# A change to a kernel

A Trainium2 kernel in raw Bass. Each change is traced through the code before it is run; then its result is given, and at the end why.

## The inputs

From the reference program:

~~~python
D_MODEL = 1024
BATCH = 1
SEQ = 1024
DEPTH = 1
DEC_BATCH = 8
DEC_SEQ = 1
PAST_LEN = 8192
PAGE_SIZE = 128
HEAD_DIM = 64
N_Q_HEADS = 8
N_KV_HEADS = 2
Q_PER_KV = N_Q_HEADS // N_KV_HEADS
ATTN_WIDTH = N_Q_HEADS * HEAD_DIM
KV_WIDTH = N_KV_HEADS * HEAD_DIM
WINDOW = 128
ROPE_THETA = 10000.0
GMLP_WIDTH = D_MODEL - ATTN_WIDTH
GMLP_GROUPS = 8
GMLP_GROUP_DIM = GMLP_WIDTH // GMLP_GROUPS
CHUNK = 128
MIX_WIDTH = ATTN_WIDTH + GMLP_WIDTH
Q_END = ATTN_WIDTH
K_END = Q_END + KV_WIDTH
V_END = K_END + KV_WIDTH
U_END = V_END + GMLP_WIDTH
IN_PROJ_WIDTH = U_END + GMLP_WIDTH
N_GROUPS = 4
EXPERTS_PER_GROUP = 8
N_EXPERTS = N_GROUPS * EXPERTS_PER_GROUP
TOP_K = 2
D_EXPERT = 256
EPS = 1e-6
NEG_INF = -1e30
kernel_name = "hymba_swa_sink_gmlp_hier_moe_step"
_drawn_inputs = setup_inputs
def setup_inputs(seed: int = 0) -> dict:
    key = jax.random.key(seed)
    ks = jax.random.split(key, 24)
    f32 = jnp.float32
    nrm = lambda k, shp, sc: jax.random.normal(k, shp, f32) * sc
    return {
        "x_prompt": nrm(ks[0], (BATCH, SEQ, D_MODEL), 1.0),
        "x_sample": nrm(ks[1], (DEC_BATCH, DEC_SEQ, D_MODEL), 1.0),
        "cache_swa_k": nrm(ks[2], (DEPTH, DEC_BATCH, WINDOW, N_KV_HEADS, HEAD_DIM), 1.0),
        "cache_swa_v": nrm(ks[3], (DEPTH, DEC_BATCH, WINDOW, N_KV_HEADS, HEAD_DIM), 1.0),
        "norm_mix_g": 1.0 + nrm(ks[4], (DEPTH, D_MODEL), 0.02),
        "w_in": nrm(ks[5], (DEPTH, D_MODEL, IN_PROJ_WIDTH), D_MODEL ** -0.5),
        "attn_sinks": nrm(ks[6], (DEPTH, N_Q_HEADS), 0.5),
        "gmlp_ln_g": 1.0 + nrm(ks[7], (DEPTH, GMLP_WIDTH), 0.02),
        "gmlp_ln_b": nrm(ks[8], (DEPTH, GMLP_WIDTH), 0.02),
        "gmlp_w_s": nrm(ks[9], (DEPTH, GMLP_GROUPS, CHUNK, CHUNK), CHUNK ** -0.5),
        "gmlp_b_s": 1.0 + nrm(ks[10], (DEPTH, GMLP_GROUPS, CHUNK), 0.1),
        "w_out": nrm(ks[11], (DEPTH, MIX_WIDTH, D_MODEL), MIX_WIDTH ** -0.5),
        "norm_ffn_g": 1.0 + nrm(ks[12], (DEPTH, D_MODEL), 0.02),
        "router_group_w": nrm(ks[13], (DEPTH, D_MODEL, N_GROUPS), D_MODEL ** -0.5),
        "router_group_b": nrm(ks[14], (DEPTH, N_GROUPS), 0.01),
        "router_expert_w": nrm(ks[15], (DEPTH, D_MODEL, N_GROUPS, EXPERTS_PER_GROUP), D_MODEL ** -0.5),
        "router_expert_b": nrm(ks[16], (DEPTH, N_GROUPS, EXPERTS_PER_GROUP), 0.01),
        "expert_w_gate": nrm(ks[17], (DEPTH, N_EXPERTS, D_MODEL, D_EXPERT), D_MODEL ** -0.5),
        "expert_w_up": nrm(ks[18], (DEPTH, N_EXPERTS, D_MODEL, D_EXPERT), D_MODEL ** -0.5),
        "expert_w_down": nrm(ks[19], (DEPTH, N_EXPERTS, D_EXPERT, D_MODEL), D_EXPERT ** -0.5),
        "final_norm_g": 1.0 + nrm(ks[20], (D_MODEL,), 0.02),
    }
def setup_inputs(seed=0):
    import zlib
    import numpy as np
    out = dict(_drawn_inputs(seed))
    spreads = {}
    factors = {'attn_sinks': 8.0,
     'gmlp_ln_g': 7.819,
     'gmlp_ln_b': 8.267,
     'router_group_b': 12.631,
     'router_expert_b': 3.974,
     'final_norm_g': 8.738,
     'norm_ffn_g': 2.668}
    for name, (base, spread) in spreads.items():
        noise = np.random.default_rng([zlib.crc32(name.encode()), seed]).standard_normal(out[name].shape)
        drawn = base * np.exp(spread * noise) if base else spread * noise
        out[name] = __import__('jax').numpy.asarray(drawn.astype(out[name].dtype))
    for name, factor in factors.items():
        out[name] = (out[name] * factor).astype(out[name].dtype)
    return out
~~~

## The kernel

This version passes the check below. Parts that the changes do not touch are left out, as marked.

~~~python
from contextlib import ExitStack
import concourse.bass as bass
from concourse import mybir
F32 = mybir.dt.float32
F32R = mybir.dt.float32r
BF16 = mybir.dt.bfloat16
I32 = mybir.dt.int32
U32 = mybir.dt.uint32
ALU = mybir.AluOpType
ACT = mybir.ActivationFunctionType
AX = mybir.AxisListType.X
P = 128
D = 1024
DC = D // P
N_PROMPT = 1024
N_SAMPLE = 8
N_TOK = N_PROMPT + N_SAMPLE
T_P = N_PROMPT // P
T = T_P + 1
# ... lines 20 to 28 left out
NGRP = 4
EPG = 8
NE = 32
# ... lines 32 to 34 left out
NEG = -1e30
# ... lines 36 to 47 left out
C_MR = C_MF + 2 * P
C_IO = C_MR + 2 * P
C_TR = C_IO + P
C_PR = C_TR + P
C_SEL = C_PR + 1
C_INV = C_SEL + N_SAMPLE
C_TILE = C_INV + T
C_CS = C_TILE + T
C_END = C_CS + T * HD
class Region:
    def __init__(self, nc, base, start, end):
        self.nc, self.base, self.at, self.end = nc, base, start, end
    def take(self, name, shape, dt):
        n = 1
        for s in shape[1:]:
            n *= s
        size = -(-n * (2 if dt == BF16 else 4) // 32) * 32
        got = self.nc.alloc_sbuf_tensor_at(name, shape, dt, offset=self.base + self.at)
        self.at += size
        assert self.at <= self.end, (name, self.at, self.end)
        return got
class Chain:
    def __init__(self, eng, sem):
        self.eng, self.sem, self.n = eng, sem, 0
# ... lines 72 to 75 left out
def build(nc, x_rows, cache_k, cache_v, mix_g, w_in, sinks_b, sink_rows, ln_g, ln_b, w_s, b_sT, b_s, w_out, ffn_g,
# ... lines 77 to 82 left out
    with ctx:
        def bank(name, n=1):
            return ctx.enter_context(nc.psum_tensor(name, [P, n * 512], F32))
        def sem(name):
            return ctx.enter_context(nc.semaphore(name))
# ... lines 88 to 90 left out
        psO = bank("psO")
        psG = bank("psG")
        base = 16512
# ... lines 94 to 96 left out
        cst = r3.take("cst", [P, C_END], F32)
# ... lines 98 to 149 left out
        wo_hi = q1.take("wo_hi", [P, DC, D], F32R)
        wo_lo = q1.take("wo_lo", [P, DC, D], F32R)
        wo_in = Region(nc, base, q1.at - 4 * DC * D, q1.at).take("wo_in", [P, DC, D], F32)
        x1a = Region(nc, base, 114688, 147456).take("x1a", [P, T_P, D], F32)
        s2 = Region(nc, base, a1, 212800)
        x1b = s2.take("x1b", [P, D], F32)
        at4 = s2.at
        m_t = [s2.take(f"m_t{b}", [P, D], F32) for b in range(2)]
# ... lines 158 to 165 stand in the diff
        w_r = s2.take("w_r", [P, DC, NGRP + NE], F32)
        b_rt = s2.take("b_rt", [P, NGRP + NE], F32)
        logits = s2.take("logits", [P, T, NGRP + NE], F32)
        s3 = Region(nc, base, s2.at, 212800)
        idx_src = s3.take("idx_src", [P, NE], I32)
# ... lines 171 to 189 stand in the diff
        wd_hi = Region(nc, base, 57344, 65536).take("wd_hi", [P, 2, D], F32R)
        for n, at in enumerate([65536, 90112, 0, 24576]):
            e = Region(nc, base, at, at + 24576)
            wg.append(e.take(f"wg{n}", [P, 2, DC, FE], F32))
            wd.append(e.take(f"wd{n}", [P, 2, D], F32))
            wd_lo.append(Region(nc, base, e.at - 8 * D, e.at).take(f"wd_lo{n}", [P, 2, D], F32R))
        s4 = Region(nc, base, at4, at4_end)
        xg = [s4.take(f"xg{b}", [P, D], F32) for b in range(2)]
        xg += [Region(nc, base, at, at + 4 * D).take(f"xg{2 + n}", [P, D], F32) for n, at in enumerate([49152, 53248])]
# ... lines 199 to 205 stand in the diff
        ic_dst = s4b.take("ic_dst", [P, 4], I32)
        s4c = Region(nc, base, at3_end, at3_end + 4 * D + 2 * D)
        xgT = s4c.take("xgT", [P, DC, P], F32)
        hidT_lo = s4c.take("hidT_lo", [P, 2, P], F32R)
        hidT = Region(nc, base, s4c.at - 4 * 2 * P, s4c.at).take("hidT", [P, 2, P], F32)
        s6 = Region(nc, base, at4, at4 + 8 * D)
# ... lines 212 to 214 left out
        s6y = Region(nc, base, 0, 57344)
        yy = [s6y.take(f"yy{b}", [P, 2, D], F32) for b in range(4)]
        ident = cst[:, C_ID:C_ID + P]
        def x1(t):
            if isinstance(t, int) and t == T_P:
                return x1b[:]
            return x1a[:, t, :] if isinstance(t, int) else x1a[:, bass.ds(t, 1), :].squeeze(1)
        def rows(ap, t, n=P):
            return ap[t * P:t * P + n, :] if isinstance(t, int) else ap[bass.ds(t * P, n), :]
        s_settled = sem("s_settled")
        s_cst = sem("s_cst")
        s_small = sem("s_small")
        s_gmix = sem("s_gmix")
        s_ws = sem("s_ws")
        s_kc = sem("s_kc")
# ... lines 230 to 277 left out
        s_sa = sem("s_sa")
# ... lines 279 to 284 left out
        s_op = sem("s_op")
# ... lines 286 to 294 left out
        s_lgo = sem("s_lgo")
        s_rv = sem("s_rv")
        s_ra = sem("s_ra")
        s_rp = sem("s_rp")
        s_idx = sem("s_idx")
        s_wg = [sem(f"s_wg{n}") for n in range(4)]
        s_wd = [sem(f"s_wd{n}") for n in range(4)]
# ... lines 302 to 311 left out
        s_dTh = sem("s_dTh")
        s_dTl = sem("s_dTl")
        s_wdh = sem("s_wdh")
        s_wdl = sem("s_wdl")
        s_dn = sem("s_dn")
# ... lines 317 to 323 left out
        o_oh = sem("o_oh")
        o_tab = sem("o_tab")
# ... lines 326 to 360 left out
        def _(sp):
# ... lines 362 to 364 left out
            def load_wo(n):
                sp.dma_start(wo_raw(n), wo_r[:, 2 * n:2 * n + 2, :]).then_inc(s_wo[n], 16)
# ... lines 367 to 375 stand in the diff
            sp.dma_start(lng[:], ln_g.to_broadcast([P, GW])).then_inc(s_small, 16)
            sp.dma_start(lnb[:], ln_b.to_broadcast([P, GW])).then_inc(s_small, 16)
            sp.dma_start(bsT[:], b_sT).then_inc(s_small, 16)
            sp.dma_start(sinkr[0:64, :], sink_rows).then_inc(s_small, 16)
            with nc.allow_non_contiguous_dma(reason="eight elements"):
                sp.dma_start(w00[0:N_SAMPLE, :], w_s[:, 0:1, 0:1].rearrange("g a b -> (a b) g")
                             .to_broadcast([N_SAMPLE, NG])).then_inc(s_small, 16)
                sp.dma_start(b00[0:N_SAMPLE, :], b_s[:, 0:1].rearrange("g a -> a g")
                             .to_broadcast([N_SAMPLE, NG])).then_inc(s_small, 16)
# ... lines 385 to 418 left out
            sp.dma_start(ffg[:], ffn_g.to_broadcast([P, D])).then_inc(s_p2, 16)
            sp.dma_start(w_r[:, :, 0:NGRP], w_rg.rearrange("(p c) n -> p c n", c=DC)).then_inc(s_p2, 16)
            sp.dma_start(w_r[:, :, NGRP:], w_re.rearrange("(p c) n -> p c n", c=DC)).then_inc(s_p2, 16)
            sp.dma_start(b_rt[:], b_r.to_broadcast([P, NGRP + NE])).then_inc(s_p2, 16)
# ... lines 423 to 426 left out
            def load_gate_up(e, k, done):
                for j, w in enumerate((w_gate, w_up)):
                    src = w[e] if isinstance(e, int) else w[bass.ds(e, 1)].squeeze(0)
                    sp.dma_start(wg[k][:, j], src.rearrange("(p c) f -> p c f", c=DC)).then_inc(done, 16)
            def load_down(e, k, done):
                src = w_down[e] if isinstance(e, int) else w_down[bass.ds(e, 1)].squeeze(0)
                sp.dma_start(wd[k][:], src.rearrange("(p c) n -> p c n", c=2)).then_inc(done, 16)
# ... lines 434 to 459 left out
            sp.wait_ge(s_op, 2 * T)
# ... lines 461 to 464 left out
            def stage4(e, k):
                sp.wait_ge(s_gu, e - 3)
                load_gate_up(e, k, s_wg[k])
                sp.wait_ge(s_dn, e - 3)
# ... lines 469 to 472 left out
            sp.wait_ge(s_dn, NE)
# ... lines 474 to 490 left out
            sp.dma_start(fing[:], fin_g.to_broadcast([P, D])).then_inc(s_fg, 16)
# ... lines 492 to 499 left out
        def _(pe):
# ... lines 501 to 598 left out
            def stage1(t):
                before = not (isinstance(t, int) and t == 0)
# ... lines 601 to 610 left out
                if before:
# ... lines 612 to 616 left out
                if before:
                    pv(t - 1, 1)
                if not sample:
                    t_x(t + 1)
                    scores(t, 0)
            pe.wait_ge(s_cst, 16)
            t_x(0)
            stage1(0)
            stage1(1)
            with pe.Fori(2, T_P - 1) as t:
# ... lines 627 to 641 left out
            def sample_rows():
                pe.wait_ge(s_sv, 2)
                nc.tensor.transpose(psO[0:64, 0:P], sT_s[:].rearrange("p g r -> p (g r)"), ident).then_inc(s_sp, 1)
# ... lines 645 to 665 left out
            def t_m(t, b):
                pe.wait_ge(s_ml[b], (t - b + 2) * 8)
                for k in range(2):
                    if isinstance(t, int) and t == 0:
                        pe.wait_ge(s_pTa if k == 0 else s_kT, 2 * T_P if k == 0 else T)
                    else:
                        pe.wait_ge(s_mh, 2 * t - 1 + k)
                        pe.wait_ge(s_mlo, 2 * t - 1 + k)
                    transposes(lambda j: m_t[b][:, (4 * k + j) * P:(4 * k + j + 1) * P], 4, psT[k]).then_inc(s_mTp, 1)
            def out_half(t, b, h):
# ... lines 676 to 691 left out
                last.then_inc(s_op, 1)
# ... lines 693 to 702 left out
            def route(t):
# ... lines 704 to 707 left out
                else:
                    pe.wait_ge(s_lgo, t)
# ... lines 710 to 713 left out
            def stage2(t, b):
# ... lines 715 to 725 left out
                    sample_out()
# ... lines 727 to 734 stand in the diff
                stage2(t + 1, 0)
            stage2(T_P - 1, 1)
# ... lines 737 to 743 stand in the diff
                last = mm(psZ[0][:, (j + 1) * NE:T * NE].rearrange("p (t e) -> p t e", e=NE), on_bf[:],
                          m_bf[:, j:j + 1, :].to_broadcast([P, T - 1 - j, NE]), start=False, stop=(j == T - 2))
# ... lines 746 to 759 stand in the diff
            def gate_up(z, w, done):
                for c in range(DC):
                    last = nc.tensor.matmul(psZ[z][:], xgT[:, c, :], w[:, :, c, :], start=(c == 0), stop=(c == DC - 1))
                last.then_inc(done, 1)
            def t_hid(done):
                transposes(lambda j: hid[:, j * P:(j + 1) * P], 2, psO).then_inc(done, 1)
            def down(w, done):
                for h in range(2):
                    for c in range(2):
                        last = nc.tensor.matmul(psS[:, h * 512:(h + 1) * 512], hidT[:, c, :],
                                                w[:, c, h * 512:(h + 1) * 512], start=(c == 0), stop=(c == 1))
                last.then_inc(done, 1)
            def down_split(k, done):
                for h in range(2):
                    n = 0
                    for c in range(2):
                        for a, w in ((hidT_hi, wd_hi), (hidT_lo, wd_hi), (hidT_hi, wd_lo[k])):
                            last = nc.tensor.matmul(psS[:, h * 512:(h + 1) * 512], a[:, c, :], w[:, c, h * 512:(h + 1) * 512],
                                                    start=(n == 0), stop=(n == 5))
                            n += 1
                last.then_inc(done, 1)
            def first_g(e, k):
# ... lines 782 to 784 left out
                    pe.wait_ge(s_gTv, e)
# ... lines 786 to 798 stand in the diff
                pe.wait_ge(s_gTv, e + 1)
# ... lines 800 to 818 left out
            pe.wait_ge(s_idx, 1)
# ... lines 820 to 827 stand in the diff
                        t_g(0, o_gTp)
# ... lines 829 to 837 left out
        def _(act):
# ... lines 839 to 846 left out
            def copy(out, in_):
                return nc.scalar.activation(out, in_, ACT.Copy)
            def set_up():
                act.wait_ge(s_tset, 1)
                copy(wsT[:, 0:4, :].rearrange("p g t -> p (g t)"), psT[0][:]).then_inc(s_eset_a, 1)
                act.wait_ge(s_tset, 3)
                copy(kcT[:, 0:4, :].rearrange("p g t -> p (g t)"), psT[0][:]).then_inc(s_eset_a, 1)
# ... lines 854 to 859 left out
            def x_hi(t):
                for b in range(2):
# ... lines 862 to 864 left out
                    copy(xT_hi[:, 4 * b:4 * b + 4, :].rearrange("p c t -> p (c t)"), psT[b][:]).then_inc(s_xh, 1)
            def exps(t, g):
# ... lines 867 to 871 left out
                nc.scalar.activation(st[:, 32 + 4 * g:36 + 4 * g], st[:, 24 + 4 * g:28 + 4 * g], ACT.Exp).then_inc(s_p, 1)
            def p_out(t, g):
# ... lines 874 to 878 left out
                copy(pT[:, 0:4, :].rearrange("p j t -> p (j t)"), psT[0][:]).then_inc(s_pTa, 1)
# ... lines 880 to 887 left out
            def shift(t):
                if isinstance(t, int) and t == 0:
                    act.wait_ge(s_zero, 1)
                else:
                    act.wait_ge(s_pv, 2 * t)
                    copy(v_t[:, 0, :], v_t[:, 1, :]).then_inc(act_step, 1)
                    act.wait_ge(act_step, t)
                act.wait_ge(s_v, t + 1)
                copy(v_t[:, 1, :], v_new[:]).then_inc(s_vs, 1)
# ... lines 897 to 906 left out
            def q_out(t):
# ... lines 908 to 910 left out
                copy(qT[:].rearrange("p c t -> p (c t)"), psG[:]).then_inc(s_qT, 1)
            def stage1(t):
                before = not (isinstance(t, int) and t == 0)
# ... lines 914 to 945 left out
            def sample_exps():
# ... lines 947 to 949 left out
                nc.scalar.activation(st[0:64, 43:44], st[0:64, 41:42], ACT.Exp).then_inc(s_sa, 1)
            def split_out(n):
                act.wait_ge(s_z, 4 * T)
                act.wait_ge(s_wo[n], 16)
                copy(wo_hi[:, 2 * n:2 * n + 2, :], wo_raw(n)).then_inc(s_whi, 1)
            def m_hi(t, b):
                for k in range(2):
                    act.wait_ge(s_mTp, 2 * t + k + 1)
                    if not (isinstance(t, int) and t < 2):
                        act.wait_ge(s_op, 2 * t - 2)
                    copy(mT_hi[b][:, 4 * k:4 * k + 4, :].rearrange("p c t -> p (c t)"), psT[k][:]).then_inc(s_mh, 1)
# ... lines 961 to 966 left out
            def h_out(t):
                act.wait_ge(s_hTp, t + 1)
# ... lines 969 to 979 stand in the diff
            m_hi(0, 0)
# ... lines 981 to 986 left out
                stage2(t + 1, 0)
# ... lines 988 to 997 stand in the diff
                    act.wait_ge(s_gu, e)
                copy(xgT[:, 0:4, :].rearrange("p c t -> p (c t)"), psT[0][:]).then_inc(s_gTa, 1)
# ... lines 1000 to 1004 left out
            def hid_out(e):
# ... lines 1006 to 1012 stand in the diff
                    act.wait_ge(s_dn, e)
                copy(wd_hi[:], wd[k][:]).then_inc(s_wdh, 1)
            def y_out(e, k):
                act.wait_ge(s_dn, e + 1)
                if not (isinstance(e, int) and e < 4):
                    act.wait_ge(s_sc4[k], (e - k) * 4)
                copy(y_t[k][:, 0:512], psS[:, 0:512]).then_inc(s_ya, 1)
            def stage4(e, k):
                b = k % 2
                silu(e, b)
                if not (isinstance(e, int) and e == NE - 1):
                    g_out(e + 1)
# ... lines 1025 to 1031 stand in the diff
            with act.Fori(4, NE - 7, 4) as e:
                for k in range(4):
# ... lines 1034 to 1039 left out
            with act.If(most > SLOTS):
                with act.Fori(0, (N_CHUNK - 1) * NE) as n:
                    act.wait_ge(o_gTp, 2 * n + 1)
                    copy(xgT[:, 0:4, :].rearrange("p c t -> p (c t)"), psT[0][:]).then_inc(o_gTa, 1)
# ... lines 1044 to 1046 left out
                    copy(hidT[:].rearrange("p c t -> p (c t)"), psO[:, 0:256]).then_inc(o_dT, 1)
                    act.wait_ge(o_dn, n + 1)
                    copy(y_t[0][:, 0:512], psS[:, 0:512]).then_inc(o_ya, 1)
# ... lines 1050 to 1064 left out
        def _(dve):
            step = Chain(dve, dve_step)
            tt = nc.vector.tensor_tensor
            ts = nc.vector.tensor_scalar
            stt = nc.vector.scalar_tensor_tensor
            cp = nc.vector.tensor_copy
            nc.vector.memset(kT[:], 0.0)
# ... lines 1072 to 1078 stand in the diff
                dve.wait_ge(s_whi, n + 1)
                for c in range(2):
                    g = 2 * (n % 4) + c
                    last = stt(out=wi_piece(wi_lo, n)[:, c, :], in0=wi_piece(wi_raw, n)[:, c, :], scalar=gmix[:, g:g + 1],
                               in1=wi_piece(wi_hi, n)[:, c, :].bitcast(F32), op0=ALU.mult, op1=ALU.subtract)
                last.then_inc(s_wlo, 1)
            def x_lo(t):
                for b in range(2):
                    dve.wait_ge(s_xh, 2 * t + b + 1)
                    dst = slice(4 * b, 4 * b + 4)
                    tt(xT_lo[:, dst, :].rearrange("p c t -> p (c t)"), psT[b][:],
                       xT_hi[:, dst, :].rearrange("p c t -> p (c t)").bitcast(F32), ALU.subtract).then_inc(s_xl, 1)
# ... lines 1091 to 1125 left out
            def softmax(t, g):
# ... lines 1127 to 1133 left out
                stt(out=s_t[g][:], in0=psS[:].rearrange("p (c s) -> p c s", c=QPK), scalar=SCALE, in1=mask,
                    op0=ALU.mult, op1=ALU.add).then_inc(s_sm, 1)
# ... lines 1136 to 1141 left out
                tt(st[:, 24 + 4 * g:28 + 4 * g], sink, mx, ALU.subtract).then_inc(s_nb, 1)
# ... lines 1143 to 1149 left out
            def att_out(t, g):
# ... lines 1151 to 1156 left out
                tt(mix_t[:, g * w:(g + 1) * w].rearrange("p (c d) -> p c d", c=QPK),
                   psO[:, g * w:(g + 1) * w].rearrange("p (c d) -> p c d", c=QPK),
                   r.unsqueeze(2).to_broadcast([P, QPK, HD]), ALU.mult).then_inc(s_att, 1)
            def gm_out(t):
# ... lines 1161 to 1167 left out
                tt(half, half, u_t[:], ALU.mult).then_inc(s_gmo, 1)
            def norm_v(t):
# ... lines 1170 to 1178 left out
                stt(out=vn_t[:], in0=vn_t[:], scalar=st[:, 6:7], in1=lnb[:], op0=ALU.mult, op1=ALU.add).then_inc(s_vn, 1)
# ... lines 1180 to 1186 left out
            def stage1(t):
                before = not (isinstance(t, int) and t == 0)
                sample = isinstance(t, int) and t == T_P
                if before:
                    softmax(t - 1, 0)
# ... lines 1192 to 1197 stand in the diff
                    p_out(t - 1, 0)
                    softmax(t - 1, 1)
                    att_out(t - 1, 0)
                rope_k(t)
                if before:
# ... lines 1203 to 1240 left out
            def sample_cache_scores():
                dve.wait_ge(s_sp, 1)
                cp(sT_s[:], psS[:].rearrange("p (g r) -> p g r", g=NKV)[:, :, 0:32]).then_inc(s_sv, 1)
# ... lines 1244 to 1253 left out
            def sample_maxima():
# ... lines 1255 to 1261 left out
                tt(st[0:64, 41:42], sinkr[0:64, :], st[0:64, 44:45], ALU.subtract).then_inc(s_sv, 1)
            def sample_weights():
                dve.wait_ge(s_sa, 1)
                step(tt(st[0:64, 45:46], st[0:64, 42:43], st[0:64, 43:44], ALU.add))
                step(nc.vector.reciprocal(st[0:64, 45:46], st[0:64, 45:46]))
                ts(s_s[:, 0:P + 1], s_s[:, 0:P + 1], st[0:64, 45:46], None, ALU.mult).then_inc(s_sv, 1)
                dve.wait_ge(s_sv, 5)
                ts(selp[:], cst[0:64, C_SEL:C_SEL + N_SAMPLE], s_s[:, P:P + 1], None, ALU.mult).then_inc(s_sv, 1)
# ... lines 1270 to 1284 left out
            def split_out(n):
                dve.wait_ge(s_whi, N_WI + n + 1)
# ... lines 1287 to 1292 stand in the diff
                    dst = slice(4 * k, 4 * k + 4)
                    tt(mT_lo[b][:, dst, :].rearrange("p c t -> p (c t)"), psT[k][:],
                       mT_hi[b][:, dst, :].rearrange("p c t -> p (c t)").bitcast(F32), ALU.subtract).then_inc(s_mlo, 1)
            def residual(t, b, h):
                if h == 0:
                    dve.wait_ge(s_xr[b], (t - b + 2) * 8)
                dve.wait_ge(s_op, 2 * t + h + 1)
                part = x1(t)[:, h * 512:(h + 1) * 512]
                tt(part, part, psZ[h][:], ALU.add).then_inc(s_x1, 1)
# ... lines 1302 to 1315 left out
            def logits_out(t):
                dve.wait_ge(s_lg, t + 1)
                dst = logits[:, t, :] if isinstance(t, int) else logits[:, bass.ds(t, 1), :].squeeze(1)
                tt(dst, psG[:, 0:NGRP + NE], b_rt[:], ALU.add).then_inc(s_lgo, 1)
            def stage2(t, b):
                first = isinstance(t, int) and t == 0
                if not (isinstance(t, int) and t == T_P):
# ... lines 1323 to 1328 stand in the diff
                    sample_gmlp()
                residual(t, b, 1)
# ... lines 1331 to 1334 left out
                    dve.wait_ge(s_kvout, 5 * 16)
                else:
# ... lines 1337 to 1344 stand in the diff
            split_out(2)
            split_out(3)
# ... lines 1347 to 1352 left out
            stage2(T_P, 0)
            h_out(T_P)
# ... lines 1355 to 1415 stand in the diff
                ts(tab2[:, 0, :], c, 0.0, OOB, ALU.is_equal, ALU.mult)
                link(stt(out=tab2[:, 1, :], in0=b, scalar=float(P), in1=a, op0=ALU.mult, op1=ALU.add))
                link(stt(out=tab2[:, 2, :], in0=tab2[:, 1, :], scalar=2.0, in1=c, op0=ALU.mult, op1=ALU.add))
                tt(idx_src[:], tab2[:, 1, :], tab2[:, 0, :], ALU.add)
# ... lines 1420 to 1428 stand in the diff
            step(tt(w_of[:, 1, :], w_of[:, 0, :], c9[6][:], ALU.mult))
            dve.wait_ge(s_rp, 2)
# ... lines 1431 to 1450 left out
            def hid_lo(e):
                dve.wait_ge(s_dTh, e + 1)
                tt(hidT_lo[:].rearrange("p c t -> p (c t)"), psO[:, 0:256],
                   hidT_hi[:].rearrange("p c t -> p (c t)").bitcast(F32), ALU.subtract).then_inc(s_dTl, 1)
            def down_lo(e, k):
                dve.wait_ge(s_wd[k], (e - k + 4) * 4)
                dve.wait_ge(s_wdh, e + 1)
                tt(wd_lo[k][:], wd[k][:], wd_hi[:].bitcast(F32), ALU.subtract).then_inc(s_wdl, 1)
            def y_out(e, k):
                dve.wait_ge(s_dn, e + 1)
# ... lines 1461 to 1463 left out
            def stage4(e, k):
# ... lines 1465 to 1468 left out
                into_hid(psZ[b][:, FE:2 * FE]).then_inc(s_hid, 1)
                if not (isinstance(e, int) and e == NE - 1):
# ... lines 1471 to 1480 stand in the diff
            g_out(0)
            src_rows(4, 0)
# ... lines 1483 to 1491 left out
            with dve.If(most > SLOTS):
                link = Chain(dve, o_step)
                with dve.Fori(0, N_CHUNK - 1) as m:
# ... lines 1495 to 1498 left out
                    dve.wait_ge(o_tab, m + 1)
# ... lines 1500 to 1514 left out
            def sum_rows(t):
# ... lines 1516 to 1519 left out
                stt(out=x1(t)[0:n], in0=yy[t % 4][0:n, 1, :], scalar=w_of[0:n, 1, t:t + 1], in1=x1(t)[0:n],
                    op0=ALU.mult, op1=ALU.add).then_inc(s_ysum, 1)
            def scale_rows(t):
# ... lines 1523 to 1526 left out
                stt(out=x1(t)[0:n], in0=x1(t)[0:n], scalar=fst[0:n, t % 2, 2:3], in1=fing[0:n], op0=ALU.mult,
                    op1=ALU.mult).then_inc(s_fo, 1)
# ... lines 1529 to 1534 left out
        def _(pool):
# ... lines 1536 to 1540 left out
            def rsqrt(out, src, tmp, done, n=P, mean=True):
# ... lines 1542 to 1544 left out
                ptt(out, tmp, small[0:n, 1:2], ALU.pow).then_inc(done, 1)
# ... lines 1546 to 1573 left out
            def gather(k, done):
                nc.gpsimd.indirect_dma_start(xg[k][:], None, h_d, bass.IndirectOffsetOnAxis(ic_src[:, k:k + 1].bitcast(U32), 0),
                                             bounds_check=T * P - 1, oob_is_err=False).then_inc(done, 16)
            def scatter(k, done):
                nc.gpsimd.indirect_dma_start(y_d, bass.IndirectOffsetOnAxis(ic_dst[:, k:k + 1].bitcast(U32), 0), y_t[k][:], None,
                                             bounds_check=2 * T * P - 1, oob_is_err=False).then_inc(done, 16)
# ... lines 1580 to 1594 left out
            pool.wait_ge(s_op, 2 * T)
# ... lines 1596 to 1639 left out
def shape_constants():
# ... lines 1641 to 1644 left out
    causal = np.where(r[None, :] <= r[:, None], 0.0, NEG)
    c[:, C_MF:C_MF + P] = NEG
    c[:, C_MF + P:C_MF + 2 * P] = causal
    c[:, C_MR:C_MR + P] = np.where(r[None, :] >= r[:, None], 0.0, NEG)
    c[:, C_MR + P:C_MR + 2 * P] = causal
    c[:, C_IO:C_IO + P] = r[None, :]
    c[:, C_TR:C_TR + P] = r[:, None] < r[None, :]
# ... lines 1652 to 1658 stand in the diff
        pos = (t * P + r if t < T_P else np.full(P, PAST)).astype(np.float32)
# ... lines 1660 to 1663 left out
def kernel(**inputs):
# ... lines 1665 to 1672 left out
    arrays = dict(
# ... lines 1674 to 1694 left out
        consts=shape_constants(),
# ... lines 1696 to 1708 left out
~~~

## The check

Each version is built for the chip and then run in the instruction-level simulator with its race detector on. The run must end, and the outputs must be finite and agree with the reference within bounds. A version can fail by a data race, a semaphore race, a deadlock, NaN or inf, wrong values, a read of memory that it has not written, or a refusal by the build. The simulator fills memory that was never written with NaN and refuses most reads of bytes that still belong to an earlier tile. The race detector takes semaphore waits and drains, with what follows from them, as order. Queue order serves between TensorE's matmuls and transposes, except in the row-tile case below; on another engine it does not order a compute instruction's write after an earlier compute instruction's read, whatever the distance. It also counts as data races, when nothing orders them, two engines on one PSUM bank and 32-partition quadrant, reads included; two matmuls from different row tiles of one tiling mode into one bank and quadrant; and two Pool instructions in which different Q7 cores both read or both write the same 16 partitions, the cores being counted from each operand's start partition. A wait on an engine's compute instruction covers its earlier compute instructions. Most reads of SBUF or PSUM bytes last written under another tensor's name are refused, padding included.

## Change 1, to the kernel above

~~~diff
--- before.py
+++ after.py
@@ -158,8 +158,11 @@
         h_t = s2.take("h_t", [P, D], F32)
         hT = s2.take("hT", [P, DC, P], F32)
         at4_end = s2.at = s_at
-        mT_hi = [s2.take(f"mT_hi{b}", [P, DC, P], F32R) for b in range(2)]
-        mT_lo = [s2.take(f"mT_lo{b}", [P, DC, P], F32R) for b in range(2)]
+        mT_hi = []
+        mT_lo = []
+        for b in range(2):
+            mT_hi.append(s2.take(f"mT_hi{b}", [P, DC, P], F32R))
+            mT_lo.append(s2.take(f"mT_lo{b}", [P, DC, P], F32R))
         at3, at3_end = s_at, s2.at
         ffg = s2.take("ffg", [P, D], F32)
         junk2 = s2.take("junk2", [P, D], BF16)
@@ -171,19 +174,21 @@
         idx_dst = s3.take("idx_dst", [P, NE], I32)
         rk = s3.take("rk", [P, 2, T], F32)
         rhs_t = s3.take("rhs_t", [P, 2, T, 3 * NE], BF16)
-        s3b = Region(nc, base, at3, at3_end)
+        s3b = Region(nc, base, at3 + 8 * D, at3_end)
         one_e = s3b.take("one_e", [P, 2, T, NE], F32)
         m_bf = s3b.take("m_bf", [P, T, NE], BF16)
         rank_s = s3b.take("rank_s", [P, T, NE], F32)
         tmp_e = s3b.take("tmp_e", [P, T, NE], F32)
         g8 = [s3b.take(f"g8_{n}", [P, T, EPG], F32) for n in range(6)]
-        c9 = [s3b.take(f"c9_{n}", [P, T], F32) for n in range(12)]
-        oh_r = s3b.take("oh_r", [P, 2, T, P], BF16)
-        tr_bf = s3b.take("tr_bf", [P, P], BF16)
-        on_bf = s3b.take("on_bf", [P, P], BF16)
+        c9 = [s3b.take(f"c9_{n}", [P, T], F32) for n in range(10)]
         tab = s3b.take("tab", [P, 3 * NE], F32)
-        tab2 = s3b.take("tab2", [P, 3, NE], F32)
-        cnt_i = s3b.take("cnt_i", [P, 1], I32)
+        s3c = Region(nc, base, at3, at3 + 8 * D)
+        oh_r = s3c.take("oh_r", [P, 2, T, P], BF16)
+        tr_bf = s3c.take("tr_bf", [P, P], BF16)
+        on_bf = s3c.take("on_bf", [P, P], BF16)
+        tab2 = s3c.take("tab2", [P, 3, NE], F32)
+        tmp_r = s3c.take("tmp_r", [P, 2, T, NE], F32)
+        cnt_i = s3c.take("cnt_i", [P, 1], I32)
         wg = []
         wd = []
         wd_lo = []
@@ -199,7 +204,7 @@
         y_t = [s4.take(f"y_t{b}", [P, D], F32) for b in range(2)]
         y_t += [s3.take(f"y_t{b}", [P, D], F32) for b in (2, 3)]
         sg = s4.take("sg", [P, FE], F32)
-        s4b = Region(nc, base, s3b.at, at3_end)
+        s4b = Region(nc, base, at3 + 8 * D, at3_end)
         hid = s4b.take("hid", [P, FE], F32)
         hidT_hi = s4b.take("hidT_hi", [P, 2, P], F32R)
         ic_src = s4b.take("ic_src", [P, 4], I32)
@@ -367,9 +372,11 @@
             sp.dma_start(gmix[:], mix_g).then_inc(s_gmix, 16)
             load_wi(0)
             sp.dma_start(x_t[:], rows(x_rows, 0)).then_inc(s_x, 16)
-            sp.dma_start(cst[:], consts).then_inc(s_cst, 16)
+            sp.dma_start(cst[:, 0:P], consts[:, 0:P]).then_inc(s_cst, 16)
             for n in range(1, N_WI):
                 load_wi(n)
+                if n == 4:
+                    sp.dma_start(cst[:, P:], consts[:, P:]).then_inc(s_cst, 16)
             sp.dma_start(ws_raw[:], w_s.rearrange("g t s -> t g s")).then_inc(s_ws, 16)
             sp.dma_start(kc_t[:], cache_k.rearrange("b s n -> s b n")).then_inc(s_kc, 16)
             sp.dma_start(sink_t[:], sinks_b.to_broadcast([P, NQ])).then_inc(s_small, 16)
@@ -727,8 +734,8 @@
                 else:
                     route(t - 1)
             sample_scores()
+            t_m(0, 0)
             sample_rows()
-            t_m(0, 0)
             stage2(0, 0)
             with pe.Fori(1, T_P - 2, 2) as t:
                 stage2(t, 1)
@@ -737,7 +744,7 @@
             stage2(T_P, 0)
             t_h(T_P)
             route(T_P)
-            pe.wait_ge(s_rv, 1)
+            pe.wait_ge(s_rv, 2)
             mm = lambda out, a, b, **k: nc.tensor.matmul(out, a, b, skip_group_check=True, **k)
             mm(psZ[0][:, 0:T * NE], tr_bf[:], m_bf[:].rearrange("p t e -> p (t e)"), start=True, stop=False)
             for j in range(T - 1):
@@ -746,14 +753,14 @@
             for j in range(T):
                 last = mm(psZ[1][:, 0:NE], on_bf[:], m_bf[:, j, :], start=(j == 0), stop=(j == T - 1))
             last.then_inc(s_rp, 1)
-            def table(done):
-                for t in range(T):
-                    for k in range(2):
+            def table(ready, before, done):
+                for k in range(2):
+                    pe.wait_ge(ready, before + k + 1)
+                    for t in range(T):
                         last = mm(psG[:, 0:3 * NE], oh_r[:, k, t, :], rhs_t[:, k, t, :],
                                   start=(t == 0 and k == 0), stop=(t == T - 1 and k == 1))
                 last.then_inc(done, 1)
-            pe.wait_ge(s_rv, 2)
-            table(s_rp)
+            table(s_rv, 2, s_rp)
             def t_g(slot, done):
                 for k in range(2):
                     transposes(lambda j: xg[slot][:, (4 * k + j) * P:(4 * k + j + 1) * P], 4, psT[k]).then_inc(done, 1)
@@ -786,13 +793,17 @@
                 t_g(k, s_gTp)
             def last_d(e, k):
                 pe.wait_ge(s_dTh, e + 1)
-                pe.wait_ge(s_dTl, e + 1)
                 if not (isinstance(e, int) and e == 0):
                     pe.wait_ge(s_ya, e)
                     pe.wait_ge(s_yv, e)
-                pe.wait_ge(s_wdh, e + 1)
-                pe.wait_ge(s_wdl, e + 1)
-                down_split(k, s_dn)
+                if isinstance(e, int) and e == NE - 1:
+                    pe.wait_ge(s_wd[k], NE // 4 * 16)
+                    down(wd[k], s_dn)
+                else:
+                    pe.wait_ge(s_dTl, e + 1)
+                    pe.wait_ge(s_wdh, e + 1)
+                    pe.wait_ge(s_wdl, e + 1)
+                    down_split(k, s_dn)
             def stage4(e, k):
                 b = k % 2
                 pe.wait_ge(s_gTa, e + 1)
@@ -820,8 +831,7 @@
             most = pe.value_load(cnt_i[0:1, 0:1], min_val=0, max_val=N_TOK)
             with pe.If(most > SLOTS):
                 with pe.Fori(0, N_CHUNK - 1) as m:
-                    pe.wait_ge(o_oh, m + 1)
-                    table(o_tab)
+                    table(o_oh, m * 2, o_tab)
                     with pe.Fori(0, NE) as e:
                         n = m * NE + e
                         pe.wait_ge(o_ga, 16 * n + 16)
@@ -969,11 +979,18 @@
                 if not (isinstance(t, int) and t == 0):
                     act.wait_ge(s_lg, t)
                 copy(hT[:, 0:4, :].rearrange("p c t -> p (c t)"), psS[:, 0:512]).then_inc(s_hTa, 1)
+            def choice_exps(a, b, done):
+                act.wait_ge(s_ra, done + 1)
+                nc.scalar.activation(g8[0][:, a:b, 0:4], g8[0][:, a:b, 0:4], ACT.Exp).then_inc(s_sa, 1)
+                act.wait_ge(s_ra, done + 2)
+                nc.scalar.activation(c9[6][:, a:b], c9[6][:, a:b], ACT.Exp).then_inc(s_sa, 1)
             def stage2(t, b):
                 if not (isinstance(t, int) and t == T_P):
                     m_hi(t + 1, 1 - b)
                 if not (isinstance(t, int) and t == 0):
                     h_out(t - 1)
+                if isinstance(t, int) and t == T_P:
+                    choice_exps(0, T - 2, 0)
                 square2(t)
             split_out(0)
             split_out(1)
@@ -988,10 +1005,7 @@
             stage2(T_P - 1, 1)
             stage2(T_P, 0)
             h_out(T_P)
-            act.wait_ge(s_ra, 1)
-            nc.scalar.activation(g8[0][:, :, 0:4], g8[0][:, :, 0:4], ACT.Exp).then_inc(s_sa, 1)
-            act.wait_ge(s_ra, 2)
-            nc.scalar.activation(c9[6][:], c9[6][:], ACT.Exp).then_inc(s_sa, 1)
+            choice_exps(T - 2, T, 2)
             def g_out(e):
                 act.wait_ge(s_gTp, 2 * e + 1)
                 if not (isinstance(e, int) and e == 0):
@@ -1006,7 +1020,8 @@
                 act.wait_ge(s_dTp, e + 1)
                 if not (isinstance(e, int) and e == 0):
                     act.wait_ge(s_dn, e)
-                copy(hidT_hi[:].rearrange("p c t -> p (c t)"), psO[:, 0:256]).then_inc(s_dTh, 1)
+                dst = hidT if isinstance(e, int) and e == NE - 1 else hidT_hi
+                copy(dst[:].rearrange("p c t -> p (c t)"), psO[:, 0:256]).then_inc(s_dTh, 1)
             def down_hi(e, k):
                 act.wait_ge(s_wd[k], (e - k + 4) * 4)
                 if not (isinstance(e, int) and e == 0):
@@ -1025,7 +1040,8 @@
                 if not (isinstance(e, int) and e == 0):
                     y_out(e - 1, (k + 3) % 4)
                 hid_out(e)
-                down_hi(e, k)
+                if not (isinstance(e, int) and e == NE - 1):
+                    down_hi(e, k)
             g_out(0)
             for k in range(4):
                 stage4(k, k)
@@ -1072,7 +1088,6 @@
             nc.vector.memset(v_t[:], 0.0)
             nc.vector.memset(small[:, 0:1], 1.0).then_inc(s_zero, 1)
             dve.wait_ge(s_zero, 1)
-            dve.wait_ge(s_cst, 16)
             dve.wait_ge(s_gmix, 16)
             def split(n):
                 dve.wait_ge(s_wi[n], 16)
@@ -1192,6 +1207,7 @@
                 else:
                     split(4)
                     split(5)
+                    dve.wait_ge(s_cst, 32)
                 rope_q(t)
                 if before:
                     gm_out(t - 1)
@@ -1287,6 +1303,52 @@
                 dve.wait_ge(s_wo[n], 16)
                 tt(wo_lo[:, 2 * n:2 * n + 2, :], wo_raw(n), wo_hi[:, 2 * n:2 * n + 2, :].bitcast(F32), ALU.subtract)\
                     .then_inc(s_wlo, 1)
+            red = nc.vector.tensor_reduce
+            def choose(a, b):
+                t = slice(a, b)
+                over = lambda x, n: x[:, t].unsqueeze(2).to_broadcast([P, b - a, n])
+                io = lambda n: cst[:, C_IO:C_IO + n].unsqueeze(1).to_broadcast([P, b - a, n])
+                def first_of(eq, n, tmp, idx, onehot):
+                    step(stt(out=tmp, in0=eq, scalar=-64.0, in1=io(n), op0=ALU.mult, op1=ALU.add))
+                    step(red(idx[:, t], tmp, AX, ALU.min))
+                    step(stt(out=onehot, in0=io(n), scalar=-64.0, in1=over(idx, n), op0=ALU.add, op1=ALU.is_equal))
+                gmax, gidx = c9[0], c9[2]
+                lg = logits[:, t, 0:NGRP]
+                step(red(gmax[:, t], lg, AX, ALU.max))
+                tt(g8[0][:, t, 0:4], lg, over(gmax, 4), ALU.subtract).then_inc(s_ra, 1)
+                step(tt(g8[1][:, t, 0:4], lg, over(gmax, 4), ALU.is_equal))
+                first_of(g8[1][:, t, 0:4], 4, g8[1][:, t, 0:4], gidx, g8[1][:, t, 0:4])
+                le = logits[:, t, NGRP:].rearrange("p t (g e) -> p t g e", g=NGRP)
+                for g in range(NGRP):
+                    o = g8[1][:, t, g:g + 1].to_broadcast([P, b - a, EPG])
+                    last = tt(tmp_e[:, t, g * EPG:(g + 1) * EPG], le[:, :, g, :], o, ALU.mult)
+                step(last)
+                esel, e2 = g8[2][:, t, :], g8[3][:, t, :]
+                step(red(esel, tmp_e[:, t, :].rearrange("p t (g e) -> p t e g", g=NGRP), AX, ALU.add))
+                m1, m2, i1, i2 = c9[3], c9[4], c9[5], c9[7]
+                eq, oh = g8[4][:, t, :], g8[5][:, t, :]
+                step(red(m1[:, t], esel, AX, ALU.max))
+                step(tt(eq, esel, over(m1, 8), ALU.is_equal))
+                first_of(eq, 8, eq, i1, oh)
+                step(stt(out=e2, in0=oh, scalar=NEG, in1=esel, op0=ALU.mult, op1=ALU.add))
+                step(red(m2[:, t], e2, AX, ALU.max))
+                step(tt(eq, e2, over(m2, 8), ALU.is_equal))
+                first_of(eq, 8, eq, i2, oh)
+                tt(c9[6][:, t], m2[:, t], m1[:, t], ALU.subtract).then_inc(s_ra, 1)
+                step(stt(out=gidx[:, t], in0=gidx[:, t], scalar=float(EPG), in1=cst[:, C_INV + a:C_INV + b], op0=ALU.mult,
+                         op1=ALU.add))
+                tt(i1[:, t], gidx[:, t], i1[:, t], ALU.add)
+                step(tt(i2[:, t], gidx[:, t], i2[:, t], ALU.add))
+                tt(one_e[:, 0, t, :], io(NE), over(i1, NE), ALU.is_equal)
+                step(tt(one_e[:, 1, t, :], io(NE), over(i2, NE), ALU.is_equal))
+                tt(m_bf[:, t, :], one_e[:, 0, t, :], one_e[:, 1, t, :], ALU.add).then_inc(s_rv, 1)
+            def table_columns(a, b):
+                t = slice(a, b)
+                for k in range(2):
+                    ts(rhs_t[:, k, t, 0:NE], one_e[:, k, t, :], cst[:, C_PR:C_PR + 1], None, ALU.mult)
+                    tt(rhs_t[:, k, t, NE:2 * NE], one_e[:, k, t, :],
+                       cst[:, C_TILE + a:C_TILE + b].unsqueeze(2).to_broadcast([P, b - a, NE]), ALU.mult)
+                    ts(rhs_t[:, k, t, 2 * NE:3 * NE], one_e[:, k, t, :], float(k + 1), None, ALU.mult)
             def m_lo(t, b):
                 for k in range(2):
                     dve.wait_ge(s_mh, 2 * t + k + 1)
@@ -1323,6 +1385,11 @@
                     m_lo(t + 1, 1 - b)
                 if not first:
                     h_out(t - 1)
+                if isinstance(t, int) and t == T_P:
+                    dve.wait_ge(s_lgo, T - 2)
+                    dve.wait_ge(s_op, 2 * T_P)
+                    choose(0, T - 2)
+                    table_columns(0, T - 2)
                 residual(t, b, 0)
                 if first:
                     sample_weights_out()
@@ -1337,8 +1404,8 @@
                     logits_out(t - 1)
                 h_rows(t)
             sample_products()
+            sample_cache_scores()
             split_out(0)
-            sample_cache_scores()
             m_lo(0, 0)
             split_out(1)
             sample_maxima()
@@ -1355,61 +1422,20 @@
             logits_out(T_P)
             dve.wait_ge(s_lgo, T)
             dve.wait_ge(s_op, 2 * T)
-            red = nc.vector.tensor_reduce
-            lg = logits[:, :, 0:NGRP]
-            gmax, gsum, gidx = c9[0], c9[1], c9[2]
-            b9 = lambda a, n: a[:, 0:T].unsqueeze(2).to_broadcast([P, T, n])
-            io = lambda n: cst[:, C_IO:C_IO + n].unsqueeze(1).to_broadcast([P, T, n])
-            step(red(gmax[:], lg, AX, ALU.max))
-            tt(g8[0][:, :, 0:4], lg, b9(gmax, 4), ALU.subtract).then_inc(s_ra, 1)
-            step(tt(g8[1][:, :, 0:4], lg, b9(gmax, 4), ALU.is_equal))
-            def first_of(eq, n, tmp, idx, onehot):
-                step(stt(out=tmp, in0=eq, scalar=-64.0, in1=io(n), op0=ALU.mult, op1=ALU.add))
-                step(red(idx[:], tmp, AX, ALU.min))
-                step(ts(idx[:], idx[:], 64.0, None, ALU.add))
-                step(tt(onehot, io(n), b9(idx, n), ALU.is_equal))
-            first_of(g8[1][:, :, 0:4], 4, g8[1][:, :, 0:4], gidx, g8[1][:, :, 0:4])
-            le = logits[:, :, NGRP:].rearrange("p t (g e) -> p t g e", g=NGRP)
-            for g in range(NGRP):
-                o = g8[1][:, :, g:g + 1].to_broadcast([P, T, EPG])
-                dst = tmp_e[:, :, g * EPG:(g + 1) * EPG]
-                last = tt(dst, le[:, :, g, :], o, ALU.mult)
-            step(last)
-            esel, e2 = g8[2], g8[3]
-            step(red(esel[:], tmp_e[:].rearrange("p t (g e) -> p t e g", g=NGRP), AX, ALU.add))
-            m1, m2, i1, i2 = c9[3], c9[4], c9[5], c9[7]
-            step(red(m1[:], esel[:], AX, ALU.max))
-            step(tt(g8[4][:], esel[:], b9(m1, 8), ALU.is_equal))
-            first_of(g8[4][:], 8, g8[4][:], i1, g8[5][:])
-            step(stt(out=e2[:], in0=g8[5][:], scalar=NEG, in1=esel[:], op0=ALU.mult, op1=ALU.add))
-            step(red(m2[:], e2[:], AX, ALU.max))
-            step(tt(g8[4][:], e2[:], b9(m2, 8), ALU.is_equal))
-            first_of(g8[4][:], 8, g8[4][:], i2, g8[5][:])
-            tt(c9[6][:], m2[:], m1[:], ALU.subtract).then_inc(s_ra, 1)
-            step(stt(out=gidx[:], in0=gidx[:], scalar=float(EPG), in1=cst[:, C_INV:C_INV + T], op0=ALU.mult, op1=ALU.add))
-            tt(i1[:], gidx[:], i1[:], ALU.add)
-            step(tt(i2[:], gidx[:], i2[:], ALU.add))
-            tt(one_e[:, 0], io(NE), b9(i1, NE), ALU.is_equal)
-            step(tt(one_e[:, 1], io(NE), b9(i2, NE), ALU.is_equal))
             cp(tr_bf[:], cst[:, C_TR:C_TR + P])
             nc.vector.memset(on_bf[:], 1.0)
-            tt(m_bf[:], one_e[:, 0], one_e[:, 1], ALU.add).then_inc(s_rv, 1)
-            for k in range(2):
-                ts(rhs_t[:, k, :, 0:NE], one_e[:, k], cst[:, C_PR:C_PR + 1], None, ALU.mult)
-                tt(rhs_t[:, k, :, NE:2 * NE], one_e[:, k],
-                   cst[:, C_TILE:C_TILE + T].unsqueeze(2).to_broadcast([P, T, NE]), ALU.mult)
-                ts(rhs_t[:, k, :, 2 * NE:3 * NE], one_e[:, k], float(k + 1), None, ALU.mult)
+            choose(T - 2, T)
+            table_columns(T - 2, T)
             dve.wait_ge(s_rp, 1)
             cp(rank_s[:].rearrange("p t e -> p (t e)"), psZ[0][:, 0:T * NE])
             step(red(c9[9][:, 0:1], psZ[1][:, 0:NE], AX, ALU.max))
             cp(cnt_i[:], c9[9][:, 0:1])
-            for k in range(2):
-                step(tt(tmp_e[:], one_e[:, k], rank_s[:], ALU.mult))
-                step(red(rk[:, k, :], tmp_e[:], AX, ALU.add))
+            step(tt(tmp_r[:], one_e[:], rank_s[:].unsqueeze(1).to_broadcast([P, 2, T, NE]), ALU.mult))
+            step(red(rk[:], tmp_r[:], AX, ALU.add))
             def one_hots(done):
                 for k in range(2):
-                    last = tt(oh_r[:, k], io(P), b9(rk[:, k, :], P), ALU.is_equal)
-                last.then_inc(done, 1)
+                    tt(oh_r[:, k], cst[:, C_IO:C_IO + P].unsqueeze(1).to_broadcast([P, T, P]),
+                       rk[:, k, :].unsqueeze(2).to_broadcast([P, T, P]), ALU.is_equal).then_inc(done, 1)
             def table_out(link, done):
                 link(cp(tab[:], psG[:, 0:3 * NE]))
                 a, b, c = tab[:, 0:NE], tab[:, NE:2 * NE], tab[:, 2 * NE:3 * NE]
@@ -1420,9 +1446,9 @@
                 link(stt(out=tab2[:, 2, :], in0=tab2[:, 2, :], scalar=-1.0, in1=tab2[:, 0, :], op0=ALU.add, op1=ALU.add))
                 cp(idx_dst[:], tab2[:, 2, :]).then_inc(done, 1)
             one_hots(s_rv)
-            dve.wait_ge(s_sa, 2)
+            dve.wait_ge(s_sa, 5)
+            gsum = c9[1]
             step(red(gsum[:], g8[0][:, :, 0:4], AX, ALU.add))
-            dve.wait_ge(s_sa, 3)
             step(ts(c9[8][:], c9[6][:], 1.0, None, ALU.add))
             step(tt(c9[8][:], c9[8][:], gsum[:], ALU.mult))
             step(nc.vector.reciprocal(w_of[:, 0, :], c9[8][:]))
@@ -1471,10 +1497,12 @@
                     g_out(e + 1)
                 if not (isinstance(e, int) and e == 0):
                     y_out(e - 1, (k + 3) % 4)
-                hid_lo(e)
+                if not (isinstance(e, int) and e == NE - 1):
+                    hid_lo(e)
                 if not (isinstance(e, int) and e >= NE - 5):
                     src_rows(e + 5, (k + 1) % 4)
-                down_lo(e, k)
+                if not (isinstance(e, int) and e == NE - 1):
+                    down_lo(e, k)
                 dst_rows(e, k)
             for k in range(4):
                 src_rows(k, k)
@@ -1652,7 +1680,8 @@
     c[:, C_PR] = r
     q = np.arange(64)
     c[q, C_SEL + (q % 32) // QPK] = 1.0
-    c[N_SAMPLE:, C_INV + T_P] = 1000.0
+    c[:, C_INV:C_INV + T] = (EPG + 1) * 64.0
+    c[N_SAMPLE:, C_INV + T_P] += 1000.0
     c[:, C_TILE:C_TILE + T] = np.arange(T)[None, :]
     inv_freq = (10000.0 ** (-np.arange(HD // 2) * 2.0 / HD)).astype(np.float32)
     for t in range(T):
~~~

### Trace

1. The hunks, in diff order.
- `mT_hi`/`mT_lo`: interleaved to hi0, lo0, hi1, lo1.
- `s3b` now starts at `at3 + 8 * D`; new `s3c` (`oh_r`, `tr_bf`, `on_bf`, `tab2`, `tmp_r`, `cnt_i`) takes the lower half; `c9` has 10 entries.
- `s4b` also starts at `at3 + 8 * D`.
- SP: the `cst` load becomes two DMAs, both on `s_cst`.
- PE: `sample_rows()` before `t_m(0, 0)`; `s_rv` wait 2; `table` waits per k; the last expert uses plain `down`; the overflow `table` call.
- ACT: `choice_exps` in two parts; last expert writes `hidT` and skips `down_hi`.
- DVE: `s_cst` wait moved and raised to 32; `choose`/`table_columns` split over tiles 0..6 and 7..8; cache scores before `split_out(0)`; `tmp_r`; `one_hots` increments twice; `s_sa` 5; last expert skips `hid_lo`/`down_lo`.
- Constants: `C_INV` base 576.

2. Space. Each mT tensor is 1024 × 4 = 4096 B, so the four fill `at3`..`at3 + 16384`, 8192 B per half. `s3b`: 2304 + 576 + 1152 + 1152 + 6 × 288 + 10 × 64 + 384 = 7936 B. `s3c`: 4608 + 256 + 256 + 384 + 2304 + 32 = 7840 B. Both fit. The `c9` indices in the printed code are 0 to 9, ten entries.

3. Does early `choose(0, 7)` overwrite a live mT buffer? `s3b` lies on hi1/lo1, last used by t = 7 (b = 1). DVE runs `dve.wait_ge(s_op, 2 * T_P)`, which is 16, and out_half of t = 7 gives increments 15 and 16. Tile 8 reads hi0/lo0, under `s3c`, whose first writes (`tr_bf`, `on_bf`) follow `dve.wait_ge(s_op, 2 * T)`. No overlap with a reader. `rhs_t` is in `s3`; its earlier tenants are in left-out lines.

4. Does `choose(0, 7)` wait on itself? `dve.wait_ge(s_lgo, T - 2)` needs 7, that is logits of t = 0..6. `stage2(7)` ends with `logits_out(6)`, before `stage2(T_P)`. `residual(7, 1, 1)` already waited for `s_op` 16. ACT waits `s_ra` 1 and 2, both made inside `choose` without any ACT result. No cycle.

5. Router semaphores. `s_ra`: 1, 2 from the first part, 3, 4 from the second; `choice_exps(T - 2, T, 2)` waits 3 and 4. `s_sa`: sample_exps 1, then 2, 3, 4, 5; DVE waits 5 before the full read of `g8[0]` and `c9[6]`. `s_rv`: 1, 2 from `m_bf`, 3, 4 from `one_hots`; PE waits 2, then `table(s_rv, 2, s_rp)` waits 3 and 4. The 2 is incremented after `tr_bf` and `on_bf` on the same engine, so it covers them. The 3 covers `table_columns`. Overflow: m = 0 waits 1, 2; m = 1 waits 3, 4; two increments per pass. These agree.

6. Index arithmetic. `first_of` leaves idx = i − 64, and the one-hot compares io − 64 with it. `gidx` becomes 8(g − 64) + 576 = 8g + 64; i1 becomes e − 64 + 8g + 64 = 8g + e. Rows past 8 in the sample tile get 1000 more. Same values as before. Each dependent pair inside `choose` has a `step` between; the unstepped `i1` add and `one_e[:, 0]` are followed by stepped instructions before their readers.

7. `s4b` over `one_e`: `hid`, `hidT_hi`, `ic_src`, `ic_dst` take 2112 B of the 2304. The last printed read of `one_e` is the stepped `tmp_r` product, so later `ic_src` writes are ordered by that step. `m_bf` starts at 2304, clear of it. `cnt_i` is in the lower half, untouched by `s4b`.

8. Table accumulation in `psG`: loop order swapped, start at (t = 0, k = 0) and stop at (8, 1), still first and last. One group, one bank. DVE reads it only after `done`.

9. The last expert, e = 31, k = 3. `s_wd[k]` wait is 32 // 4 × 16 = 128; the ordinary formula gives (31 − 3 + 4) × 4 = 128. `hidT` shares `hidT_lo`'s bytes; ACT waits `s_dn` 31 before writing, so expert 30's reads are over. `hidT` is written by ACT under its own name, `wd[3]` by the DMA under its own, and `down_lo` does not convert it. Both matmul operands are F32. `s_dTh` 32 is the wait PE keeps. Closed.

10. The order of `sample_rows()` and `t_m(0, 0)`: PE needs `s_sv` 2 before `t_m`. DVE now runs `sample_cache_scores()`, the writer of the transposed `sT_s`, before `split_out(0)` and `m_lo(0, 0)`. The increments between are partly left out; what is printed shows no cycle.

11. The split `cst` load. SP issues
`sp.dma_start(cst[:, 0:P], consts[:, 0:P]).then_inc(s_cst, 16)`, then `load_wi(1)` to `load_wi(4)`, then `sp.dma_start(cst[:, P:], consts[:, P:]).then_inc(s_cst, 16)`. PE does `pe.wait_ge(s_cst, 16)` followed by `t_x(0)`, which uses `ident`, `cst[:, C_ID:C_ID + P]`. DVE waits 32 before `rope_q(0)`. The 32 is the total and means both landed.

12. Can PE's 16 be met by anything except the first DMA? Between the two issues the printed lines have no `sp.wait_ge`; `load_wi` is in left-out lines 362 to 364, three lines before `load_wo`. Each `s_wi[n]` is its own semaphore (`dve.wait_ge(s_wi[n], 16)`), and no consumption wait is visible there. So nothing shown orders the second DMA's issue after the first one's completion or after PE's wait.

13. Does the shared queue help? The Trainium skill's DMA page says completion is not FIFO per issuing engine: each participating SDMA engine posts its own +1, and where two in-flight DMAs share a semaphore a wait can pass on the later one's early increments. Here the second DMA could supply, say, 4 while the first has 12, and 16 is reached with part of the identity missing. The intervening four weight loads make that unlikely in time, but do not order it.

14. Of the other shared semaphores, `s_kvout` has a printed wait of 5 × 16, `s_wd` and `s_wg` have one semaphore per slot, `s_xr` one per buffer. Before the change `s_cst` had one DMA, so 16 was its total. The new 16 is an intermediate value with two possible contributors.

15. Weighing. Space, indices, the router split and the last expert close by count and wait. The fault is PE's `pe.wait_ge(s_cst, 16)`, first met near the start of stage 1: two unordered 16-increments can satisfy it. The same gap exposes `ident`, but the ambiguous wait itself comes first. The only escape is a wait hidden in `load_wi`, for which the printed lines give no sign. The forecast is a semaphore race on `s_cst`.

Verdict before the run: it fails with a semaphore race (chance of passing: 17 in 100).

### Result

The version failed with a semaphore race.

~~~text
SemaphoreRace: PE (I-514) waits for semaphore $101 s_cst >= 16, which can be met by SP (I-189) (incremented it to 16) and also by SP (I-194) (incremented it to 32): on hardware the wait may pass after either.
~~~

## Trying a fix

Steps 11 to 13 found it: PE's `s_cst` >= 16 can be met by SP I-189, the identity load, or I-194, the remainder. A repair must order the second increment; an SP wait for 16 does so without another semaphore and keeps the split.

~~~diff
--- before.py
+++ after.py
@@ -377,4 +377,5 @@
                 load_wi(n)
                 if n == 4:
+                    sp.wait_ge(s_cst, 16)
                     sp.dma_start(cst[:, P:], consts[:, P:]).then_inc(s_cst, 16)
             sp.dma_start(ws_raw[:], w_s.rearrange("g t s -> t g s")).then_inc(s_ws, 16)
~~~

The second load is issued only after the first has posted its full 16, so PE's 16 means the identity has landed and DVE's 32 still means both. The new wait needs only a DMA already issued, so it closes no cycle. The remaining risk is a hidden second fault: a left-out reader of the later constants behind a wait of 16, or the reordered sample work. The printed counts and spaces agree, so passing is likelier. Chance of passing: 77 in 100.

The patched version passed the check.

The pass bears out the cause and shows no second fault. The patch cures it: the second increment is ordered after the first load's full count, though the patched version was not run on a chip. It gives up an overlap: SP issues the second load, and all that follows on its queue, only once the first has landed. A separate semaphore for the identity would need no such wait, so the try's "A repair must order the second increment" is too strict. The printed lines show no second such wait to mend.

## Why change 1 failed

An increment that a wait did not count is safe when ordered after the wait or after the increments it counted; the detector's message applies this, and the Trainium skill's DMA page gives the reason. Before the change one load fed the semaphore, so its count was a total. A chip can read a partly loaded identity: the four weight loads between give no order across the DMA engines.

The trace in hindsight. The forecast was right, and steps 11 to 13 decided it. The failing run settles the doubt of steps 12 and 15: no hidden wait in `load_wi` orders the second load.

Steps 1 and 10 reverse one hunk: the change puts `t_m(0, 0)` before `sample_rows()`, so PE does not need `s_sv` 2 before `t_m(0, 0)`. Step 4 is wrong on a detail: DVE's `stage2(7)` ends with `h_rows(7)`, just after `logits_out(6)`; that still precedes `stage2(T_P)`, so the conclusion stands.

Step 3 rested partly on left-out lines for the earlier tenants of `rhs_t`, and step 10 on left-out increments of `s_sv`; the patched version keeps both pieces of code, so the check accepts them.

To carry over. When two DMA loads share a semaphore, as after a split, check that every wait on its semaphore is for the total of all increments that can be in flight; a wait for the first piece alone needs a semaphore of its own, or the second load issued only after the first has landed or after that wait has passed.
